# A change to a kernel

A Trainium2 kernel in Tile for eight cores. Each change is traced through the code before it is run; then its result is given, and at the end why.

## The inputs

From the reference program:

~~~python
D_MODEL = 1024
BATCH = 1
SEQ = 512
DEPTH = 2
A_HEADS = 4
A_KDIM = 128
A_VDIM = 128
A_CHUNK = 64
B_GROUPS = 4
B_GDIM = 128
B_CHUNK = 128
C_QHEADS = 8
C_KVHEADS = 2
C_HDIM = 64
C_WINDOW = 128
C_BLOCK = 128
ROPE_THETA = 500000.0
ROPE_DIM = C_HDIM // 4
N_BRANCH = 3
D_FF = 4 * D_MODEL
EPS = 1e-6
A_KW = A_HEADS * A_KDIM
A_VW = A_HEADS * A_VDIM
B_W = B_GROUPS * B_GDIM
C_QW = C_QHEADS * C_HDIM
C_KVW = C_KVHEADS * C_HDIM
BRANCH_W = A_VW
SPLIT_SIZES = (A_KW, A_VW, A_KW, A_KW, A_VW, B_W, B_W, C_QW, C_KVW, C_KVW, N_BRANCH * D_MODEL)
D_IN = sum(SPLIT_SIZES)
kernel_name = 'hybrid_hgrn2_gmlp_swa_encoder'
_drawn_inputs = setup_float32
def setup_float32(seed: int = 0) -> dict:
    key = jax.random.key(0)
    ks = jax.random.split(key, 14)
    f32 = jnp.float32
    def nrm(k, shape, scale):
        return jax.random.normal(k, shape, f32) * scale
    return {
        'x': nrm(ks[0], (BATCH, SEQ, D_MODEL), 1.0),
        'w_in': nrm(ks[1], (DEPTH, D_MODEL, D_IN), D_MODEL ** -0.5),
        'ln1': 1.0 + nrm(ks[2], (DEPTH, D_MODEL), 0.02),
        'lb_logits': nrm(ks[3], (DEPTH, 2, A_KW), 0.5),
        'a_norm': 1.0 + nrm(ks[4], (DEPTH, A_VDIM), 0.02),
        'w_s': nrm(ks[5], (DEPTH, B_GROUPS, B_CHUNK, B_CHUNK), B_CHUNK ** -0.5),
        'b_s': 1.0 + nrm(ks[6], (DEPTH, B_GROUPS, B_CHUNK), 0.1),
        'sink': nrm(ks[7], (DEPTH, C_QHEADS), 0.5),
        'w_br': nrm(ks[8], (DEPTH, N_BRANCH, BRANCH_W, D_MODEL), BRANCH_W ** -0.5),
        'w_out': nrm(ks[9], (DEPTH, D_MODEL, D_MODEL), D_MODEL ** -0.5),
        'ln2': 1.0 + nrm(ks[10], (DEPTH, D_MODEL), 0.02),
        'w_up': nrm(ks[11], (DEPTH, D_MODEL, D_FF), D_MODEL ** -0.5),
        'w_down': nrm(ks[12], (DEPTH, D_FF, D_MODEL), D_FF ** -0.5),
        'final_norm': 1.0 + nrm(ks[13], (D_MODEL,), 0.02),
    }
def setup_float32(seed=0):
    import zlib
    import numpy as np
    out = dict(_drawn_inputs(seed))
    spreads = {}
    factors = {}
    for name, (base, spread) in spreads.items():
        noise = np.random.default_rng([zlib.crc32(name.encode()), seed]).standard_normal(out[name].shape)
        drawn = base * np.exp(spread * noise) if base else spread * noise
        out[name] = jnp.asarray(drawn.astype(out[name].dtype))
    for name, factor in factors.items():
        out[name] = (out[name] * factor).astype(out[name].dtype)
    return out
def setup_inputs():
    return {k: jnp.asarray(v).astype(jnp.bfloat16) for k, v in setup_float32(0).items()}
~~~

## The kernel

This version passes the check below. Parts that the changes do not touch are left out, as marked.

~~~python
import ml_dtypes
import numpy as np
from concourse import bass, mybir
A = mybir.AluOpType
F = mybir.ActivationFunctionType
X = mybir.AxisListType.X
BF = mybir.dt.bfloat16
F32 = mybir.dt.float32
U16 = mybir.dt.uint16
I32 = mybir.dt.int32
GROUPS = [list(range(8))]
EPS = 1e-6
ALL = ("core_a", "core_b", "hbm")
LNEXP = "natural_log_exp_and_others"
def input_shard_spec():
    return {
        "lb_logits": (None, None, ALL),
        "w_s": (None, ("core_a", "core_b"), None, None),
        "b_s": (None, ("core_a", "core_b"), None),
        "sink": (None, ALL),
        "w_up": (None, None, ALL),
        "w_down": (None, ALL, None),
    }
def _constants():
    i = np.arange(128)
    ident = np.eye(128)
# ... lines 27 to 31 left out
    ones = np.ones((128, 128))
# ... lines 33 to 61 left out
def kernel(tc, ins, outs):
    nc = tc.nc
    V, S, T, G = nc.vector, nc.scalar, nc.tensor, nc.gpsimd
# ... lines 65 to 75 left out
    ):
        def psum(name, main=False):
            return pp.tile([128, 512], F32, name=name, tag="main" if main else "side", bufs=5 if main else 3)
        def psum_bf(name, main=False):
            return pp.tile([128, 1024], BF, name=name, tag="main" if main else "side", bufs=5 if main else 3)
        def mm(out, lhsT, rhs, first, last, **kw):
            return T.matmul(out, lhsT=lhsT, rhs=rhs, start=first, stop=last, skip_group_check=True, **kw)
        def busy(n):
            p = psum("busy")
            for _ in range(n):
                mm(p[:], ident, xnow[0][:, 0, :], True, True)
        xnow = [None]
        def bc(ap, n):
            return ap.unsqueeze(2).broadcast_to([ap.shape[0], ap.shape[1], n])
        SYNC = mybir.DependencyInfo(mybir.DependencyClass.Sync, mybir.DependencyReason.DATA)
        def after(inst, *earlier):
            for one in earlier:
                if one is not None:
                    tc.add_manual_dep(inst.ins, one.ins.name, SYNC, reason="pace")
            return inst
        def ld(out, in_, *earlier):
            return after(nc.sync.dma_start(out=out, in_=in_), *earlier)
        class Chain:
            def __init__(self, depth):
                self.depth, self.done, self.todo = depth, [], []
            def add(self, out, in_):
                self.todo.append((out, in_))
            def pump(self, n=None, anchor=None):
                n = len(self.todo) if n is None else n
                for _ in range(min(n, len(self.todo))):
                    prev = self.done[-self.depth] if len(self.done) >= self.depth else None
                    self.done.append(ld(*self.todo.pop(0), prev, anchor))
        x = ins["x"][0]
        NC = 13 * 128 + 2
        cst = cp.tile([128, NC], BF, name="cst")
        xo = sp.tile([64, 1024], BF, name="xo", tag="pr")
        ld(xo[:], x[bass.ds(pid * 64, 64), :])
        ld(cst[:, 0:256], c_packed[:, 0:256])
        ident, ones, perm = cst[:, 0:128], cst[:, 128:256], cst[:, 256:384]
        m_prev, m_next = cst[:, 384:512], cst[:, 512:640]
        MX, MY, MU, MW = [[cst[:, 640 + 256 * n + 128 * d : 768 + 256 * n + 128 * d] for d in range(2)] for n in range(4)]
        MT = cst[:, 1664:1666]
        rows0 = cp.tile([16, 128], BF, name="rows0")
        ld(rows0[:], ins["ln1"][:, :].rearrange("l (k p) -> (l k) p", p=128))
        NR = 30
        rows = cp.tile([NR, 128], BF, name="rows")
# ... lines 122 to 126 left out
        sinks = cp.tile([128, 2], BF, name="sinks")
        w_in = [ins["w_in"][l].rearrange("(k p) n -> p k n", p=128) for l in range(2)]
        W = []
        for l in range(2):
            W.append(
                dict(
                    f=wp.tile([128, 8, 128], BF, name=f"wf{l}", tag="wf"),
                    q=wp.tile([128, 8, 128], BF, name=f"wq{l}", tag="wq"),
                    tm=wp.tile([128, 8, 320], BF, name=f"wtm{l}", tag="wtm"),
                    c=wp.tile([128, 8, 128], BF, name=f"wc{l}", tag="wc"),
                    gz=wp.tile([128, 8, 384], BF, name=f"wgz{l}", tag="wgz"),
                    g=wp.tile([128, 8, 512], BF, name=f"wg{l}", tag="wg"),
                    br=wp.tile([128, 12, 1024], BF, name=f"wbr{l}", tag="wbr"),
                    o=wp.tile([128, 8, 1024], BF, name=f"wo{l}", tag="wo"),
                    up=wp.tile([128, 8, 512], BF, name=f"wup{l}", tag="wup"),
                    dn=wp.tile([128, 4, 1024], BF, name=f"wdn{l}", tag="wdn"),
                    ws=wp.tile([128, 128], BF, name=f"wws{l}"),
                )
            )
        def in_parts(l):
            w, src = W[l], w_in[l]
            h, kv, p64 = (pid // 2) * 128, (pid // 4) * 64, pid * 64
            def part(dst, off, n):
                return dst, src[:, :, bass.ds(off, n)]
            return dict(
                f=[part(w["f"][:, :, 0:64], 1024 + p64, 64), part(w["f"][:, :, 64:128], 1536 + p64, 64)],
                c=[part(w["c"][:, :, 0:64], 3584 + p64, 64), part(w["c"][:, :, 64:128], 4096 + kv, 64)],
                tm=[
                    part(w["tm"][:, :, 0:128], 512 + h, 128),
                    part(w["tm"][:, :, 128:192], 3072 + p64, 64),
                    part(w["tm"][:, :, 192:256], 4224 + kv, 64),
                    part(w["tm"][:, :, 256:320], 2560 + p64, 64),
                ],
                q=[part(w["q"][:, :, 64 * d : 64 * d + 64], p64, 64) for d in range(2)],
                gz=[(w["gz"][:, :, 128 * b : 128 * b + 128], src[:, :, bass.ds(4352 + 1024 * b + pid * 128, 128)]) for b in (0, 2, 1)],
                g=[(w["g"][:, k : k + 2, :], src[:, k : k + 2, 2048:2560]) for k in range(0, 8, 2)],
            )
        def br_parts(l):
            src = ins["w_br"][l].rearrange("b (k p) n -> p (b k) n", p=128)
            return [(W[l]["br"][:, k, :], src[:, k, :]) for b in (2, 1, 0) for k in range(4 * b, 4 * b + 4)]
        def o_parts(l):
            src = ins["w_out"][l].rearrange("(k p) n -> p k n", p=128)
            return [(W[l]["o"][:, k, :], src[:, k, :]) for k in range(8)]
        def up_parts(l):
            src = ins["w_up"][l].rearrange("(k p) n -> p k n", p=128)
            return [(W[l]["up"][:, k : k + 2, :], src[:, k : k + 2, :]) for k in range(0, 8, 2)]
        def dn_parts(l):
            src = ins["w_down"][l].rearrange("(k p) n -> p k n", p=128)
            return [(W[l]["dn"][:, k, :], src[:, k, :]) for k in range(4)]
        S.preload_act_table_set(LNEXP)
        parts = in_parts(0)
# ... lines 178 to 181 left out
        rp = cp.tile([128, 1024], F32, name="rp")
        G.memset(rp[:, 0:512], 1.0)
        G.memset(rp[:, 512:1024], 0.0)
        for lo in (0, 64):
            ld(rp[lo : lo + 16, :], c_rope[lo : lo + 16, :])
        def zeros(name, shape):
            o = cp.tile(shape, BF, name=name)
            G.memset(o[:], 0.0)
            return o
# ... lines 191 to 193 left out
        st = zeros("st", [128, 8, 128])
        qo, ko = zeros("qo", [128, 512]), zeros("ko", [128, 512])
        atd = [zeros("atf", [128, 256]), zeros("atb", [128, 256])]
        onef = cp.tile([128, 128], F32, name="onef")
        G.memset(onef[:], 1.0)
        E_ = mybir.EngineType
        fixed = tc.manual_schedule(engines={E_.PE, E_.Activation, E_.DVE, E_.Pool})
        fixed.__enter__()
        eps = cp.tile([128, 2], F32, name="eps")
        V.memset(eps[:, 0:1], EPS)
        V.memset(eps[:, 1:2], 40.0)
        forty = eps[:, 1:2]
        def rstd_exp(out, ss, scale, p=128):
            S.activation(out=out, in_=ss, func=F.Ln, scale=scale, bias=eps[0:p, 0:1])
            return S.activation(out=out, in_=out, func=F.Exp, scale=-0.5)
        xT = sp.tile([128, 8, 64], F32, name="xT0", tag="xT", bufs=2)
# ... lines 210 to 213 left out
        vec = cp.tile([128, 46], F32, name="vec")
# ... lines 215 to 218 left out
        class Spread:
            def __init__(self, name, which, pieces):
                self.which, self.n, self.sent, self.added = which, 8 // pieces, 0, 0
                self.xn = sp.tile([128, 8, 512], BF, name="xn_" + name, tag="xn")
                self.rsb = sp.tile([128, 512], F32, name="rsb_" + name, tag="rsb")
                self.xw = sp.tile([128, 8, 64], BF, name="xw_" + name, tag="xw")
                self.sq = sp.tile([128, 8, 64], BF, name="sq_" + name, tag="sq")
                self.rs = sp.tile([128, 64], F32, name="rs_" + name, tag="rs")
                self.outs = [self.xn[:], self.rsb[:]]
            def cols(self, c):
                return slice(self.n * c, self.n * c + self.n)
            def piece(self, cc, sem, x_):
                sl = self.cols(self.sent)
                V.tensor_tensor(out=self.xw[:, sl], in0=x_[:, sl], in1=bc(lnw[:, self.which, sl], 64), op=A.mult)
                dst = self.xn[:, sl]
                n = cc.remote_dma_broadcast_einops(dst.rearrange("p k (r f) -> p k r f", r=8), self.xw[:, sl], remote_sem=sem, repeat="R p k f -> S p k R f")
                cc.wait_inc(sem, n, acquire=[dst])
                S.activation(out=self.sq[:, sl], in_=x_[:, sl], func=F.Square)
                self.sent += 1
            def add(self):
                if self.added == 0:
                    self.ss = psum("ss_spread")
                sl = self.cols(self.added)
                for k in range(sl.start, sl.stop):
                    mm(self.ss[:, 0:64], ones, self.sq[:, k, :], k == 0, k == 7)
                self.added += 1
            def scale(self, cc, sem):
                self.made = rstd_exp(self.rs[:], self.ss[:, 0:64], 1.0 / 1024)
                n = cc.remote_dma_broadcast_einops(self.rsb[:].rearrange("p (r f) -> p r f", r=8), self.rs[:], remote_sem=sem, repeat="R p f -> S p R f")
                cc.wait_inc(sem, n, acquire=[self.rsb[:]])
        sent = Spread("l0", 0, 2)
        with tc.collective(replica_groups=GROUPS, shared_outs=sent.outs, sems=3) as cc:
# ... lines 251 to 266 left out
        m_diag = cp.tile([128, 512], U16, name="m_diag")
# ... lines 268 to 278 left out
        sm = cp.tile([128, 16], F32, name="sm")
        V.tensor_copy(sm[:, 0:2], sinks[:])
        V.tensor_scalar(out=sm[:, 2:4], in0=sm[:, 0:2], scalar1=-1.0, scalar2=None, op0=A.mult)
        lb, noml = sm[:, 4:5], sm[:, 6:7]
        V.tensor_tensor(out=lb, in0=vec[:, 40:41], in1=vec[:, 41:42], op=A.subtract)
        V.tensor_scalar(out=lb, in0=lb, scalar1=80.0, scalar2=None, op0=A.min)
        S.activation(out=lb, in_=lb, func=F.Exp)
        V.tensor_scalar(out=lb, in0=lb, scalar1=1.0, scalar2=None, op0=A.add)
        V.reciprocal(out=lb, in_=lb)
        V.tensor_scalar(out=noml, in0=lb, scalar1=1.0, scalar2=None, op0=A.subtract)
        def layer(l, sent, xT, lbB=None):
# ... lines 290 to 294 left out
            def f32t(name, tag=None):
                return sp.tile([128, 512], F32, name=name, tag=tag or name)
            def bft(name):
                return sp.tile([128, 512], BF, name=name)
            def quarters(ap):
                return ap.rearrange("p (i c) -> p i c", i=4)
            def cols(wt, p, k0=0, k1=8):
                for k in range(k0, k1):
                    mm(p[:], wt[:, k, :], xn[:, k, :], k == 0, k == 7)
            yA = sp.tile([128, 8, 64], BF, name="yA")
            yB = sp.tile([128, 8, 64], BF, name="yB")
            yC = sp.tile([128, 8, 64], BF, name="yC")
            tg = sp.tile([128, 3, 8, 64], BF, name="tg")
            stat = sp.tile([128, 8], F32, name="stat")
            stats = sp.tile([128, 8, 8], F32, name="stats")
            rC = sp.tile([128, 8, 64], BF, name="rC")
            rG = sp.tile([128, 3, 8, 64], BF, name="rG")
            rB = sp.tile([128, 8, 64], BF, name="rB")
            rA = sp.tile([128, 8, 64], BF, name="rA")
# ... lines 314 to 322 left out
            def q_out():
                S.activation(out=qb[:], in_=pq[:], func=F.Copy, scale=noml if l else -1.0)
# ... lines 325 to 327 left out
            cc = block.__enter__()
            def a2a(dst, src, k):
                n = cc.remote_dma_broadcast_einops(dst, src, remote_sem=cc.sems[k], rearrange="R p S f -> S p R f")
                cc.wait_inc(cc.sems[k], n, acquire=[dst])
            tms = sp.tile([128, 4, 320], BF, name="tms")
            ptm = {}
            def token_major(i, lo=0, hi=320):
                p = ptm[i] = psum("ptm")
                for k in range(8):
                    mm(p[:, lo:hi], xn[:, k, 128 * i : 128 * i + 128], w["tm"][:, k, lo:hi], k == 0, k == 7)
            def token_out(i, lo=0, hi=320):
                S.activation(out=tms[:, i, lo:hi], in_=ptm[i][:, lo:hi], func=F.Copy, scale=rsT[:, i : i + 1])
            cut_ = 192 if l == 0 else 320
# ... lines 341 to 344 left out
            rsT = sp.tile([128, 4], F32, name="rsT")
# ... lines 346 to 348 left out
            token_major(2, 0, cut_)
            zc = bft("zc")
            def c_proj():
                p = psum("pc", bool(l))
                cols(w["c"], p)
                return p
            if l:
                pc = c_proj()
            cosr, sinr = f32t("cosr"), f32t("sinr")
            G.tensor_tensor(out=cosr[:], in0=rp[:, 0:512], in1=rsb[:], op=A.mult)
            G.tensor_tensor(out=sinr[:], in0=rp[:, 512:1024], in1=rsb[:], op=A.mult)
            e, L1 = f32t("e"), f32t("L1")
            L1b = sp.tile([128, 4, 128], BF, name="L1b")
# ... lines 362 to 364 left out
            for h in range(2):
# ... lines 366 to 372 left out
                else:
                    le = sp.tile([128, 2, 128], F32, name="le", bufs=2)
# ... lines 375 to 383 left out
            def sums(M, name):
                p = psum(name, True)
                for i in range(4):
                    for d in range(2):
                        mm(p[64 * d : 64 * d + 64, 128 * i : 128 * i + 128], L1b[:, i, 64 * d : 64 * d + 64], M[d], True, True)
                return p
# ... lines 390 to 409 left out
            pW = sums(MW, "pW")
            S.activation(out=Ek[:], in_=xx[:], func=F.Exp)
            if l:
                S.copy(out=zc[:], in_=pc[:])
            token_out(3, 0, cut_)
            dec = sp.tile([128, 8], F32, name="dec")
# ... lines 416 to 421 left out
            if l == 0:
# ... lines 423 to 427 left out
            if l == 0:
                pc = c_proj()
                S.copy(out=zc[:], in_=pc[:])
            t1, t2 = bft("t1"), bft("t2")
            av, au = tms[:, :, 128:192], tms[:, :, 256:320]
            gt = sp.tile([128, 4, 64], F32, name="gt")
            G.tensor_tensor(out=gt[:], in0=av, in1=av, op=A.mult)
            G.tensor_tensor(out=t1[:], in0=zc[:], in1=cosr[:], op=A.mult)
            C1 = 0.044715 * 1.5957691216057308
            us = sp.tile([128, 2, 256], F32, name="us")
            gut = us[:, 0].rearrange("p (i c) -> p i c", i=4)
            gub = sp.tile([128, 2, 4, 64], F32, name="gub")
            gv, gu = gub[:, 0], gub[:, 1]
            kd, qd, qi = bft("kd"), bft("qd"), bft("qi")
            def blk(b, lo, hi):
                return pS[b % 2][lo:hi, 128 * (b // 2) : 128 * (b // 2) + 128]
            def chain(n):
                m = 7 - n
                if n == 0:
                    V.tensor_copy(st[0:64, 1, :], blk(0, 0, 64))
                    V.tensor_copy(st[64:128, 6, :], blk(7, 64, 128))
                else:
                    V.scalar_tensor_tensor(out=st[0:64, n + 1, :], in0=st[0:64, n, :], scalar=dec[0:64, n : n + 1], in1=blk(n, 0, 64), op0=A.mult, op1=A.add)
                    V.scalar_tensor_tensor(out=st[64:128, m - 1, :], in0=st[64:128, m, :], scalar=dec[64:128, m : m + 1], in1=blk(m, 64, 128), op0=A.mult, op1=A.add)
            def half(ap, d, h):
                return ap[64 * d : 64 * d + 64, 0:512].rearrange("p (b h t) -> p b h t", h=2, t=32)[:, :, h, :]
# ... lines 454 to 456 left out
            chain(0)
            chain(1)
            chain(2)
            V.scalar_tensor_tensor(out=gt[:], in0=gt[:], scalar=1.0 / 0.044715, in1=av, op0=A.add, op1=A.mult)
            S.activation(out=gt[:], in_=gt[:], func=F.Exp, scale=-C1)
# ... lines 462 to 464 left out
            V.tensor_scalar(out=gt[:], in0=gt[:], scalar1=1e18, scalar2=None, op0=A.min)
# ... lines 466 to 475 left out
            ato = sp.tile([128, 256], BF, name="ato")
# ... lines 477 to 479 left out
            S.activation(out=gt[:], in_=gt[:], func=F.Ln, bias=1.0)
# ... lines 481 to 489 left out
            sqv = sp.tile([128, 4, 64], F32, name="sqv")
            qh = sp.tile([64, 512], BF, name="qh")
            kh = sp.tile([64, 512], BF, name="kh")
            G.tensor_tensor(out=qh[:], in0=t1[0:64, :], in1=t2[0:64, :], op=A.add)
            G.tensor_tensor(out=kh[:], in0=t1[64:128, :], in1=t2[64:128, :], op=A.add)
# ... lines 495 to 500 left out
            def o_part(b, lhsT, rhs, last):
                mm(poA[b % 2][:, 64 * (b // 2) : 64 * (b // 2) + 64], lhsT, rhs, False, last)
# ... lines 503 to 508 left out
            V.tensor_tensor(out=gv, in0=gt[:], in1=av, op=A.mult)
            S.activation(out=sqv[:], in_=gv, func=F.Square)
            for n in range(4, 7):
                chain(n)
            V.tensor_reduce(out=stat[:, 0:4], in_=gv, axis=X, op=A.add)
            V.tensor_reduce(out=stat[:, 4:8], in_=sqv[:], axis=X, op=A.add)
            n = cc.remote_dma_broadcast_einops(stats[:], stat[:], remote_sem=cc.sems[0], repeat="R p f -> S p R f")
            cc.wait_inc(cc.sems[0], n, acquire=[stats[:]])
# ... lines 517 to 526 left out
            v8 = lambda ap: ap.rearrange("p (s f) -> p s f", s=8)
            pgz, gx = {}, {}
            def gate_mm(b, h):
                if h == 0:
                    pgz[b] = psum("pgz")
                cols(w["gz"][:, :, 128 * b : 128 * b + 128], pgz[b], 4 * h, 4 * h + 4)
            def gate_in(b):
                gx[b] = sp.tile([128, 512], F32, name="gtmp", bufs=2)
                V.tensor_tensor(out=gx[b][:], in0=pgz[b][:], in1=rsb[:], op=A.mult)
            def gate_out(b):
                S.activation(out=tg[:, b], in_=v8(gx[b][:]), func=F.Tanh, scale=0.5)
                a2a(rG[:, b], tg[:, b], (2, 5, 6)[b])
            wsT = sp.tile([128, 128], BF, name="wsT")
# ... lines 540 to 546 left out
            mx = sp.tile([128, 24], F32, name="mx")
            pr = sp.tile([128, 4, 384], BF, name="pr", tag="pr")
            pT = sp.tile([128, 4, 384], BF, name="pT")
# ... lines 550 to 561 left out
            def soft(n0):
                two = slice(n0, n0 + 2)
                for n in (n0, n0 + 1):
                    V.reduce_max(out=mx[:, n : n + 1], in_=psc[n][:, 0 : (spans[n][1] - spans[n][0]) * 128], axis=X)
                V.tensor_tensor(out=mx[:, 4 + n0 : 6 + n0], in0=mx[:, two], in1=mx[:, 20 + n0 : 22 + n0], op=A.mult)
                V.tensor_scalar(out=mx[:, 4 + n0 : 6 + n0], in0=mx[:, 4 + n0 : 6 + n0], scalar1=nsink, scalar2=None, op0=A.min)
                for n in (n0, n0 + 1):
                    nk = (spans[n][1] - spans[n][0]) * 128
                    S.activation(out=pr[:, n, 0:nk], in_=psc[n][:, 0:nk], func=F.Exp, scale=mx[:, 16 + n : 17 + n], bias=mx[:, 4 + n : 5 + n], accum_out=mx[:, 8 + n : 9 + n])
            def turn_p(n, eng):
                lo, hi = spans[n]
                nk = (hi - lo) * 128
                t = psum_bf("ptr", True)
                for b in range(hi - lo):
                    T.transpose(t[:, 128 * b : 128 * b + 128], pr[:, n, 128 * b : 128 * b + 128], ident)
                (S.copy if eng is S else V.tensor_copy)(out=pT[:, n, 0:nk], in_=t[:, 0:nk])
            zg = sp.tile([128, 256], F32, name="zg")
            V.tensor_tensor(out=quarters(zg[:]), in0=quarters(pg[:, 0:256]), in1=rs[:].unsqueeze(1).broadcast_to([128, 4, 64]), op=A.mult)
            S.activation(out=us[:, 1], in_=zg[:], func=F.Exp, scale=-1.0)
            V.scalar_tensor_tensor(out=gut, in0=gut, scalar=1.0 / 0.044715, in1=au, op0=A.add, op1=A.mult)
            S.activation(out=us[:, 0], in_=us[:, 0], func=F.Exp, scale=-C1)
# ... lines 583 to 585 left out
            soft(2)
            ms = sp.tile([128, 16], F32, name="ms")
# ... lines 588 to 593 left out
            V.tensor_scalar(out=us[:], in0=us[:], scalar1=1e18, scalar2=None, op0=A.min)
            S.activation(out=mx[:, 12:16], in_=mx[:, 4:8], func=F.Exp, bias=sink)
            turn_p(0, V)
            turn_p(1, V)
            turn_p(2, S)
            turn_p(3, S)
            V.tensor_tensor(out=mx[:, 8:12], in0=mx[:, 8:12], in1=mx[:, 12:16], op=A.add)
            V.reciprocal(out=mx[:, 8:12], in_=mx[:, 8:12])
            oa = sp.tile([128, 4, 64], F32, name="oa")
            oaf = oa[:].rearrange("p h f -> p (h f)")
            va = rA[:].rearrange("p (h two) f -> p h two f", two=2)
            G.tensor_tensor(out=oa[:], in0=va[:, :, 0, :], in1=va[:, :, 1, :], op=A.add)
            sqa = sp.tile([128, 4, 64], BF, name="sqa")
            S.activation(out=y, in_=var, func=F.Ln, bias=eps[:, 0:1])
            S.activation(out=y, in_=y, func=F.Exp, scale=-0.5)
            S.activation(out=us[:], in_=us[:], func=F.Ln, bias=1.0)
            S.activation(out=us[:], in_=us[:], func=F.Exp, scale=-1.0)
            S.activation(out=sqa[:], in_=oa[:], func=F.Square)
            gate_in(0)
# ... lines 613 to 618 left out
            vn = sp.tile([128, 4, 64], BF, name="vn")
# ... lines 620 to 629 left out
            psa = psum("psa", True)
            mm(psa[:, 0:256], ones, sqa[:], True, True)
# ... lines 632 to 634 left out
            rsa = sp.tile([128, 256], F32, name="rsa")
            S.activation(out=rsa[:], in_=psa[:, 0:256], func=F.Ln, scale=1.0 / 128, bias=eps[:, 0:1])
            S.activation(out=rsa[:], in_=rsa[:], func=F.Exp, scale=-0.5)
# ... lines 638 to 641 left out
            gate_mm(1, 1)
            V.tensor_copy(yB[:], v8(t[:, 0:512]))
            a2a(rB[:], yB[:], 3)
            gate_in(2)
            V.tensor_tensor(out=oaf, in0=oaf, in1=zg[:], op=A.mult)
            ya = sp.tile([128, 4, 64], BF, name="ya")
            V.scalar_tensor_tensor(out=ya[:].rearrange("p h f -> p (h f)"), in0=oaf, scalar=anorm, in1=rsa[:], op0=A.mult, op1=A.mult)
            gate_out(0)
            gate_out(2)
# ... lines 651 to 653 left out
            def pair_sum(src, name):
                o = sp.tile([128, 4, 64], BF, name=name)
                v = src[:].rearrange("p (h two) f -> p h two f", two=2)
                V.tensor_tensor(out=o[:], in0=v[:, :, 0, :], in1=v[:, :, 1, :], op=A.add)
                return o
# ... lines 659 to 668 left out
            for b in (0, 2, 1):
                m = sp.tile([128, 8, 64], BF, name=f"mg{b}")
                V.scalar_tensor_tensor(out=m[:], in0=rG[:, b], scalar=1.0, in1=v8(pbr[b][:]), op0=A.add, op1=A.mult)
                mg[b] = m
            mT = sp.tile([128, 8, 64], BF, name="mT")
            V.tensor_tensor(out=mT[:], in0=mg[0][:], in1=mg[2][:], op=A.add)
            V.tensor_tensor(out=mT[:], in0=mT[:], in1=mg[1][:], op=A.add)
            x2 = sp.tile([128, 8, 64], F32, name="x2", tag="L1")
            xh = sp.tile([128, 8, 64], BF, name="xh")
            xa = sp.tile([128, 8, 512], BF, name="xa")
            po = psum("pout")
            with tc.collective(replica_groups=GROUPS, shared_outs=[xa[:]], sems=4) as cc:
                for c in range(4):
                    sl = slice(2 * c, 2 * c + 2)
                    for j in range(2 * c, 2 * c + 2):
                        for k in range(8):
                            mm(po[:, 64 * j : 64 * j + 64], w["o"][:, k, 128 * j : 128 * j + 128], mT[:, k, :], k == 0, k == 7)
                    V.scalar_tensor_tensor(out=x2[:, sl], in0=po[:, 128 * c : 128 * c + 128].rearrange("p (j f) -> p j f", j=2), scalar=0.5, in1=xT[:, sl], op0=A.mult, op1=A.add)
# ... lines 687 to 689 left out
                    )
                    cc.wait_inc(cc.sems[c], n, acquire=[xa[:, sl]])
            pu = [psum(f"pu{n}", True) for n in range(4)]
            sq2 = sp.tile([128, 8, 64], BF, name="sq2", tag="sq")
            S.activation(out=sq2[:], in_=x2[:], func=F.Square)
            r2 = sp.tile([128, 64], F32, name="r2")
# ... lines 696 to 707 left out
            hh = sp.tile([128, 4, 512], BF, name="hh", tag="pr")
            for n in range(4):
                rl = sp.tile([128, 512], BF, name="rl", tag="le", bufs=2)
                S.activation(out=rl[:], in_=pu[n][:], func=F.Relu)
                V.tensor_tensor(out=hh[:, n, :], in0=rl[:], in1=rl[:], op=A.mult)
            if l == 0:
                parts = in_parts(1)
                for key in ("f", "q", "tm", "c", "gz"):
# ... lines 716 to 718 left out
            x3 = sp.tile([128, 8, 64], F32, name="x3", tag="xT", bufs=2)
            rda = sp.tile([128, 4, 8, 128], BF, name="rda")
# ... lines 721 to 724 left out
            for c in range(4):
                dsend = sp.tile([128, 8, 2, 64], BF, name=f"ds{c}", tag="gtmp", bufs=2)
# ... lines 727 to 732 left out
                n = cc.remote_dma_broadcast_einops(rda[:, c], dsend[:].rearrange("p s j f -> p s (j f)"), remote_sem=cc.sems[c], rearrange="R p S f -> S p R f")
                cc.wait_inc(cc.sems[c], n, acquire=[rda[:, c]])
            def finish(c):
                psr = psum("psr", True)
                for r in range(8):
                    mm(psr[:, 0:128], ident, rda[:, c, r, :], r == 0, r == 7)
                sl = slice(2 * c, 2 * c + 2)
                V.tensor_tensor(out=x3[:, sl], in0=psr[:, 0:128].rearrange("p (j f) -> p j f", j=2), in1=r2[:].unsqueeze(1).broadcast_to([128, 2, 64]), op=A.mult)
                V.tensor_tensor(out=x3[:, sl], in0=x3[:, sl], in1=x2[:, sl], op=A.add)
            if nxt:
                for c in range(4):
                    finish(c)
                    nxt.piece(cc, cc.sems[4 + c], x3)
# ... lines 746 to 750 left out
                for one_ in parts["g"] + br_parts(1) + o_parts(1) + up_parts(1) + dn_parts(1):
# ... lines 752 to 755 left out
            t = psum_bf("fint")
            pss = psum("fss")
            xw = sp.tile([128, 8, 64], BF, name="xw_fin", tag="xw")
            sq = sp.tile([128, 8, 64], BF, name="sq_fin", tag="sq")
            def turn(c):
                for k in (2 * c, 2 * c + 1):
                    mm(pss[0:64, 0:1], sq[:, k, :], ones[:, 0:1], k == 0, k == 7)
                    T.transpose(t[0:64, 128 * k : 128 * k + 128], xw[:, k, :], ident)
# ... lines 764 to 771 left out
            rf = sp.tile([64, 1], F32, name="rf")
            rstd_exp(rf[:], pss[0:64, 0:1], 1.0 / 1024, 64)
            fo = sp.tile([64, 4, 256], BF, name="fo", tag="e")
            fa = wp.tile([64, 4, 8, 256], BF, name="fa", tag="wbr")
            with tc.collective(replica_groups=GROUPS, shared_outs=[fa[:]], sems=4) as cc:
                for c in range(4):
                    piece = t[0:64, 256 * c : 256 * c + 256]
# ... lines 779 to 782 left out
                    n = cc.remote_dma_broadcast_einops(fa[:, c], fo[:, c, :], remote_sem=cc.sems[c], repeat="R p f -> S p R f")
                    cc.wait_inc(cc.sems[c], n, acquire=[fa[:, c]])
            for c in range(4):
                ld(outs[0][0][:, 256 * c : 256 * c + 256].rearrange("(r p) f -> p r f", r=8), fa[:, c])
        sent, x3 = layer(0, sent, xT)
        dlb = cp.tile([128, 128], F32, name="dlb")
        V.tensor_scalar(out=dlb[:], in0=ident, scalar1=lb, scalar2=None, op0=A.mult)
        plb = psum("plb")
        mm(plb[:, 0:128], onef[:], dlb[:], True, True)
        lbB = cp.tile([128, 128], F32, name="lbB")
        S.copy(out=lbB[:], in_=plb[:, 0:128])
# ... lines 794 to 796 left out
~~~

## The check

Each version is built for the chip and then run in the instruction-level simulator with its race detector on. The run must end, and the outputs must be finite and agree with the reference within bounds. A version can fail by a data race, a semaphore race, a deadlock, NaN or inf, wrong values, a read of memory that it has not written, or a refusal by the build. The simulator fills memory that was never written with NaN and refuses most reads of bytes that still belong to an earlier tile. Tile gives a tile its slot at its first write; tiles of one tag take their slots in the order in which the code first writes them, while other ready work may be reordered; a deadlock over slots is found when the kernel is built.

## Change 1, to the kernel above

~~~diff
--- before.py
+++ after.py
@@ -80,10 +80,10 @@
             return pp.tile([128, 1024], BF, name=name, tag="main" if main else "side", bufs=5 if main else 3)
         def mm(out, lhsT, rhs, first, last, **kw):
             return T.matmul(out, lhsT=lhsT, rhs=rhs, start=first, stop=last, skip_group_check=True, **kw)
-        def busy(n):
+        def busy(n, src=None):
             p = psum("busy")
             for _ in range(n):
-                mm(p[:], ident, xnow[0][:, 0, :], True, True)
+                mm(p[:], ident, xnow[0][:, 0, :] if src is None else src, True, True)
         xnow = [None]
         def bc(ap, n):
             return ap.unsqueeze(2).broadcast_to([ap.shape[0], ap.shape[1], n])
@@ -348,12 +348,6 @@
             token_major(1, 0, cut_)
             token_major(2, 0, cut_)
             zc = bft("zc")
-            def c_proj():
-                p = psum("pc", bool(l))
-                cols(w["c"], p)
-                return p
-            if l:
-                pc = c_proj()
             cosr, sinr = f32t("cosr"), f32t("sinr")
             G.tensor_tensor(out=cosr[:], in0=rp[:, 0:512], in1=rsb[:], op=A.mult)
             G.tensor_tensor(out=sinr[:], in0=rp[:, 512:1024], in1=rsb[:], op=A.mult)
@@ -409,8 +403,6 @@
             Ek, Ed, Wx, E1 = bft("Ek"), bft("Ed"), bft("Wx"), bft("E1")
             pW = sums(MW, "pW")
             S.activation(out=Ek[:], in_=xx[:], func=F.Exp)
-            if l:
-                S.copy(out=zc[:], in_=pc[:])
             token_out(3, 0, cut_)
             dec = sp.tile([128, 8], F32, name="dec")
             S.activation(out=dec[:], in_=pD[:, 0:8], func=F.Exp, scale=-1.0)
@@ -419,50 +411,46 @@
                 for j in range(2):
                     mm(pS[j][:, 128 * i : 128 * i + 128], ksT[64 * j : 64 * j + 64, 128 * i : 128 * i + 128], vA[64 * j : 64 * j + 64, i, :], True, True)
             S.activation(out=Wx[:], in_=pW[:], func=F.Exp, scale=-1.0)
+            def blk(b, lo, hi):
+                return pS[b % 2][lo:hi, 128 * (b // 2) : 128 * (b // 2) + 128]
+            S.copy(st[0:64, 1, :], blk(0, 0, 64))
+            S.copy(st[64:128, 6, :], blk(7, 64, 128))
             if l == 0:
                 cols(w["q"], pq)
                 q_out()
             S.activation(out=Ed[:], in_=xx[:], func=F.Exp, scale=-1.0)
             pU = sums(MU, "pU")
             S.activation(out=E1[:], in_=pU[:], func=F.Exp, scale=-1.0)
-            if l == 0:
-                pc = c_proj()
-                S.copy(out=zc[:], in_=pc[:])
+            pc = psum("pc")
+            cols(w["c"], pc)
+            S.copy(out=zc[:], in_=pc[:])
             t1, t2 = bft("t1"), bft("t2")
             av, au = tms[:, :, 128:192], tms[:, :, 256:320]
             gt = sp.tile([128, 4, 64], F32, name="gt")
             G.tensor_tensor(out=gt[:], in0=av, in1=av, op=A.mult)
-            G.tensor_tensor(out=t1[:], in0=zc[:], in1=cosr[:], op=A.mult)
             C1 = 0.044715 * 1.5957691216057308
             us = sp.tile([128, 2, 256], F32, name="us")
             gut = us[:, 0].rearrange("p (i c) -> p i c", i=4)
             gub = sp.tile([128, 2, 4, 64], F32, name="gub")
             gv, gu = gub[:, 0], gub[:, 1]
             kd, qd, qi = bft("kd"), bft("qd"), bft("qi")
-            def blk(b, lo, hi):
-                return pS[b % 2][lo:hi, 128 * (b // 2) : 128 * (b // 2) + 128]
             def chain(n):
                 m = 7 - n
-                if n == 0:
-                    V.tensor_copy(st[0:64, 1, :], blk(0, 0, 64))
-                    V.tensor_copy(st[64:128, 6, :], blk(7, 64, 128))
-                else:
-                    V.scalar_tensor_tensor(out=st[0:64, n + 1, :], in0=st[0:64, n, :], scalar=dec[0:64, n : n + 1], in1=blk(n, 0, 64), op0=A.mult, op1=A.add)
-                    V.scalar_tensor_tensor(out=st[64:128, m - 1, :], in0=st[64:128, m, :], scalar=dec[64:128, m : m + 1], in1=blk(m, 64, 128), op0=A.mult, op1=A.add)
+                V.scalar_tensor_tensor(out=st[0:64, n + 1, :], in0=st[0:64, n, :], scalar=dec[0:64, n : n + 1], in1=blk(n, 0, 64), op0=A.mult, op1=A.add)
+                V.scalar_tensor_tensor(out=st[64:128, m - 1, :], in0=st[64:128, m, :], scalar=dec[64:128, m : m + 1], in1=blk(m, 64, 128), op0=A.mult, op1=A.add)
             def half(ap, d, h):
                 return ap[64 * d : 64 * d + 64, 0:512].rearrange("p (b h t) -> p b h t", h=2, t=32)[:, :, h, :]
             V.tensor_tensor(out=kd[:], in0=pk[:, 0:512], in1=Ek[:], op=A.mult)
             for d in range(2):
                 V.tensor_tensor(out=half(ko, d, d), in0=half(pk, d, d), in1=half(Wx, d, d), op=A.mult)
-            chain(0)
             chain(1)
             chain(2)
-            V.scalar_tensor_tensor(out=gt[:], in0=gt[:], scalar=1.0 / 0.044715, in1=av, op0=A.add, op1=A.mult)
-            S.activation(out=gt[:], in_=gt[:], func=F.Exp, scale=-C1)
             for d in range(2):
                 V.tensor_tensor(out=half(qo, d, 1 - d), in0=half(qb, d, 1 - d), in1=half(Wx, d, 1 - d), op=A.mult)
             V.tensor_tensor(out=qd[:], in0=qb[:], in1=Ed[:], op=A.mult)
-            V.tensor_scalar(out=gt[:], in0=gt[:], scalar1=1e18, scalar2=None, op0=A.min)
+            V.scalar_tensor_tensor(out=gt[:], in0=gt[:], scalar=1.0 / 0.044715, in1=av, op0=A.add, op1=A.mult)
+            S.activation(out=gt[:], in_=gt[:], func=F.Exp, scale=-C1)
+            G.tensor_scalar(out=gt[:], in0=gt[:], scalar1=1e18, scalar2=None, op0=A.min)
             pO = psum("pO", True)
             for b in range(8):
                 i, j = b // 2, b % 2
@@ -477,6 +465,7 @@
             S.copy(out=ato[:], in_=pO[:, 0:256])
             psw = psum("psw")
             mm(psw[:], perm, zc[:], True, True)
+            G.tensor_tensor(out=t1[:], in0=zc[:], in1=cosr[:], op=A.mult)
             S.activation(out=gt[:], in_=gt[:], func=F.Ln, bias=1.0)
             S.activation(out=gt[:], in_=gt[:], func=F.Exp, scale=-1.0)
             swb = bft("swb")
@@ -491,7 +480,8 @@
             qh = sp.tile([64, 512], BF, name="qh")
             kh = sp.tile([64, 512], BF, name="kh")
             G.tensor_tensor(out=qh[:], in0=t1[0:64, :], in1=t2[0:64, :], op=A.add)
-            G.tensor_tensor(out=kh[:], in0=t1[64:128, :], in1=t2[64:128, :], op=A.add)
+            G.tensor_tensor(out=gv, in0=gt[:], in1=av, op=A.mult)
+            S.activation(out=sqv[:], in_=gv, func=F.Square)
             chain(3)
             for d in range(2):
                 V.copy_predicated(atd[d][:], m_diag[:, 256 * d : 256 * d + 256], pd[d][:, 0:256])
@@ -506,14 +496,8 @@
                 for at in (ato, atd[0], atd[1]):
                     o_part(b, vA[tk, i, :], at[tk, 64 * i : 64 * i + 64], False)
             V.tensor_tensor(out=qi[:], in0=qb[:], in1=E1[:], op=A.mult)
-            V.tensor_tensor(out=gv, in0=gt[:], in1=av, op=A.mult)
-            S.activation(out=sqv[:], in_=gv, func=F.Square)
             for n in range(4, 7):
                 chain(n)
-            V.tensor_reduce(out=stat[:, 0:4], in_=gv, axis=X, op=A.add)
-            V.tensor_reduce(out=stat[:, 4:8], in_=sqv[:], axis=X, op=A.add)
-            n = cc.remote_dma_broadcast_einops(stats[:], stat[:], remote_sem=cc.sems[0], repeat="R p f -> S p R f")
-            cc.wait_inc(cc.sems[0], n, acquire=[stats[:]])
             for b in (3, 4, 2, 5, 1, 6, 0, 7):
                 o_part(b, st[:, b, :], qi[:, 64 * b : 64 * b + 64], True)
             for j in range(2):
@@ -524,6 +508,7 @@
                     op=A.mult,
                 )
             a2a(rA[:], yA[:], 4)
+            V.tensor_tensor(out=kh[:], in0=t1[64:128, :], in1=t2[64:128, :], op=A.add)
             v8 = lambda ap: ap.rearrange("p (s f) -> p s f", s=8)
             pgz, gx = {}, {}
             def gate_mm(b, h):
@@ -578,12 +563,35 @@
             zg = sp.tile([128, 256], F32, name="zg")
             V.tensor_tensor(out=quarters(zg[:]), in0=quarters(pg[:, 0:256]), in1=rs[:].unsqueeze(1).broadcast_to([128, 4, 64]), op=A.mult)
             S.activation(out=us[:, 1], in_=zg[:], func=F.Exp, scale=-1.0)
-            V.scalar_tensor_tensor(out=gut, in0=gut, scalar=1.0 / 0.044715, in1=au, op0=A.add, op1=A.mult)
-            S.activation(out=us[:, 0], in_=us[:, 0], func=F.Exp, scale=-C1)
             gate_mm(0, 0)
             gate_mm(0, 1)
             soft(0)
+            V.tensor_reduce(out=stat[:, 0:4], in_=gv, axis=X, op=A.add)
+            V.tensor_reduce(out=stat[:, 4:8], in_=sqv[:], axis=X, op=A.add)
+            n = cc.remote_dma_broadcast_einops(stats[:], stat[:], remote_sem=cc.sems[0], repeat="R p f -> S p R f")
+            cc.wait_inc(cc.sems[0], n, acquire=[stats[:]])
+            oa = sp.tile([128, 4, 64], F32, name="oa")
+            oaf = oa[:].rearrange("p h f -> p (h f)")
+            va = rA[:].rearrange("p (h two) f -> p h two f", two=2)
+            G.tensor_tensor(out=oa[:], in0=va[:, :, 0, :], in1=va[:, :, 1, :], op=A.add)
+            sqa = sp.tile([128, 4, 64], BF, name="sqa")
             soft(2)
+            S.activation(out=sqa[:], in_=oa[:], func=F.Square)
+            S.activation(out=mx[:, 12:16], in_=mx[:, 4:8], func=F.Exp, bias=sink)
+            psa = psum("psa", True)
+            mm(psa[:, 0:256], ones, sqa[:], True, True)
+            V.scalar_tensor_tensor(out=gut, in0=gut, scalar=1.0 / 0.044715, in1=au, op0=A.add, op1=A.mult)
+            turn_p(0, V)
+            turn_p(1, V)
+            turn_p(2, S)
+            turn_p(3, S)
+            S.activation(out=us[:, 0], in_=us[:, 0], func=F.Exp, scale=-C1)
+            rsa = sp.tile([128, 256], F32, name="rsa")
+            S.activation(out=rsa[:], in_=psa[:, 0:256], func=F.Ln, scale=1.0 / 128, bias=eps[:, 0:1])
+            S.activation(out=rsa[:], in_=rsa[:], func=F.Exp, scale=-0.5)
+            V.tensor_tensor(out=mx[:, 8:12], in0=mx[:, 8:12], in1=mx[:, 12:16], op=A.add)
+            V.reciprocal(out=mx[:, 8:12], in_=mx[:, 8:12])
+            V.tensor_scalar(out=us[:], in0=us[:], scalar1=1e18, scalar2=None, op0=A.min)
             ms = sp.tile([128, 16], F32, name="ms")
             mean, var, sq_, y = ms[:, 0:4], ms[:, 4:8], ms[:, 8:12], ms[:, 12:16]
             V.tensor_reduce(out=ms[:, 0:8], in_=stats[:].rearrange("p r c -> p c r"), axis=X, op=A.add)
@@ -591,31 +599,17 @@
             V.tensor_tensor(out=sq_, in0=mean, in1=mean, op=A.mult)
             V.tensor_tensor(out=var, in0=var, in1=sq_, op=A.subtract)
             V.tensor_scalar(out=var, in0=var, scalar1=0.0, scalar2=None, op0=A.max)
-            V.tensor_scalar(out=us[:], in0=us[:], scalar1=1e18, scalar2=None, op0=A.min)
-            S.activation(out=mx[:, 12:16], in_=mx[:, 4:8], func=F.Exp, bias=sink)
-            turn_p(0, V)
-            turn_p(1, V)
-            turn_p(2, S)
-            turn_p(3, S)
-            V.tensor_tensor(out=mx[:, 8:12], in0=mx[:, 8:12], in1=mx[:, 12:16], op=A.add)
-            V.reciprocal(out=mx[:, 8:12], in_=mx[:, 8:12])
-            oa = sp.tile([128, 4, 64], F32, name="oa")
-            oaf = oa[:].rearrange("p h f -> p (h f)")
-            va = rA[:].rearrange("p (h two) f -> p h two f", two=2)
-            G.tensor_tensor(out=oa[:], in0=va[:, :, 0, :], in1=va[:, :, 1, :], op=A.add)
-            sqa = sp.tile([128, 4, 64], BF, name="sqa")
+            S.activation(out=us[:], in_=us[:], func=F.Ln, bias=1.0)
+            S.activation(out=us[:], in_=us[:], func=F.Exp, scale=-1.0)
             S.activation(out=y, in_=var, func=F.Ln, bias=eps[:, 0:1])
             S.activation(out=y, in_=y, func=F.Exp, scale=-0.5)
-            S.activation(out=us[:], in_=us[:], func=F.Ln, bias=1.0)
-            S.activation(out=us[:], in_=us[:], func=F.Exp, scale=-1.0)
-            S.activation(out=sqa[:], in_=oa[:], func=F.Square)
-            gate_in(0)
             gate_mm(2, 0)
             pq_ = psum("pvo", True)
             for n, (lo, hi) in enumerate(spans):
                 for b in range(lo, hi):
                     mm(pq_[:, 64 * n : 64 * n + 64], pT[:, n, 128 * (b - lo) : 128 * (b - lo) + 128], tms[:, b, 192:256], b == lo, b == hi - 1)
             V.tensor_tensor(out=ycp[:, :, bass.ds(par, 64)], in0=quarters(pq_[:, 0:256]), in1=bc(mx[:, 8:12], 64), op=A.mult)
+            gate_in(0)
             vn = sp.tile([128, 4, 64], BF, name="vn")
             for i in range(4):
                 V.tensor_scalar(out=vn[:, i, :], in0=gv[:, i, :], scalar1=mean[:, i : i + 1], scalar2=y[:, i : i + 1], op0=A.subtract, op1=A.mult)
@@ -627,27 +621,22 @@
             a2a(rC[:], yC[:], 1)
             pm = psum("pm", True)
             mm(pm[:, 0:256], wsT[:], vn[:], True, True)
-            psa = psum("psa", True)
-            mm(psa[:, 0:256], ones, sqa[:], True, True)
             gate_mm(1, 0)
             G.tensor_tensor(out=gu, in0=gut, in1=au, op=A.mult)
             G.tensor_tensor(out=zg[:], in0=zg[:], in1=us[:, 1], op=A.mult)
-            rsa = sp.tile([128, 256], F32, name="rsa")
-            S.activation(out=rsa[:], in_=psa[:, 0:256], func=F.Ln, scale=1.0 / 128, bias=eps[:, 0:1])
-            S.activation(out=rsa[:], in_=rsa[:], func=F.Exp, scale=-0.5)
             V.scalar_tensor_tensor(out=ybp[:, :, bass.ds(par, 64)], in0=pm[:, 0:256].rearrange("p (i c) -> p i c", i=4), scalar=bs, in1=gu, op0=A.add, op1=A.mult)
             t = psum_bf("ybt", True)
             for i in range(4):
                 T.transpose(t[:, 128 * i : 128 * i + 128], ybp[:, i, :], ident)
+            gate_out(0)
             gate_mm(1, 1)
+            gate_in(2)
             V.tensor_copy(yB[:], v8(t[:, 0:512]))
             a2a(rB[:], yB[:], 3)
-            gate_in(2)
+            gate_out(2)
             V.tensor_tensor(out=oaf, in0=oaf, in1=zg[:], op=A.mult)
             ya = sp.tile([128, 4, 64], BF, name="ya")
             V.scalar_tensor_tensor(out=ya[:].rearrange("p h f -> p (h f)"), in0=oaf, scalar=anorm, in1=rsa[:], op0=A.mult, op1=A.mult)
-            gate_out(0)
-            gate_out(2)
             gate_in(1)
             gate_out(1)
             block.__exit__(None, None, None)
@@ -676,14 +665,14 @@
             x2 = sp.tile([128, 8, 64], F32, name="x2", tag="L1")
             xh = sp.tile([128, 8, 64], BF, name="xh")
             xa = sp.tile([128, 8, 512], BF, name="xa")
-            po = psum("pout")
             with tc.collective(replica_groups=GROUPS, shared_outs=[xa[:]], sems=4) as cc:
                 for c in range(4):
                     sl = slice(2 * c, 2 * c + 2)
+                    po = psum("pout")
                     for j in range(2 * c, 2 * c + 2):
                         for k in range(8):
-                            mm(po[:, 64 * j : 64 * j + 64], w["o"][:, k, 128 * j : 128 * j + 128], mT[:, k, :], k == 0, k == 7)
-                    V.scalar_tensor_tensor(out=x2[:, sl], in0=po[:, 128 * c : 128 * c + 128].rearrange("p (j f) -> p j f", j=2), scalar=0.5, in1=xT[:, sl], op0=A.mult, op1=A.add)
+                            mm(po[:, 64 * (j % 2) : 64 * (j % 2) + 64], w["o"][:, k, 128 * j : 128 * j + 128], mT[:, k, :], k == 0, k == 7)
+                    V.scalar_tensor_tensor(out=x2[:, sl], in0=po[:, 0:128].rearrange("p (j f) -> p j f", j=2), scalar=0.5, in1=xT[:, sl], op0=A.mult, op1=A.add)
                     V.tensor_tensor(out=xh[:, sl], in0=x2[:, sl], in1=bc(lnw[:, 2 + l, sl], 64), op=A.mult)
                     n = cc.remote_dma_broadcast_einops(
                         xa[:, sl].rearrange("p k (r f) -> p k r f", r=8), xh[:, sl], remote_sem=cc.sems[c], repeat="R p k f -> S p k R f"
@@ -712,7 +701,7 @@
                 V.tensor_tensor(out=hh[:, n, :], in0=rl[:], in1=rl[:], op=A.mult)
             if l == 0:
                 parts = in_parts(1)
-                for key in ("f", "q", "tm", "c", "gz"):
+                for key in ("f", "q", "tm", "c"):
                     for one in parts[key]:
                         loads.add(*one)
                 loads.pump(anchor=made)
@@ -742,25 +731,27 @@
             if nxt:
                 for c in range(4):
                     finish(c)
+                    if c in (1, 2):
+                        busy(5, hh[:, 0, :])
                     nxt.piece(cc, cc.sems[4 + c], x3)
                     if c:
                         nxt.add()
                 nxt.add()
                 nxt.scale(cc, cc.sems[8])
                 block.__exit__(None, None, None)
-                for one_ in parts["g"] + br_parts(1) + o_parts(1) + up_parts(1) + dn_parts(1):
+                for one_ in parts["g"] + parts["gz"] + br_parts(1) + o_parts(1) + up_parts(1) + dn_parts(1):
                     loads.add(*one_)
                 loads.pump(anchor=nxt.made)
                 return nxt, x3
             block.__exit__(None, None, None)
-            t = psum_bf("fint")
+            ft = [psum_bf("fint0"), psum_bf("fint1")]
             pss = psum("fss")
             xw = sp.tile([128, 8, 64], BF, name="xw_fin", tag="xw")
             sq = sp.tile([128, 8, 64], BF, name="sq_fin", tag="sq")
             def turn(c):
                 for k in (2 * c, 2 * c + 1):
                     mm(pss[0:64, 0:1], sq[:, k, :], ones[:, 0:1], k == 0, k == 7)
-                    T.transpose(t[0:64, 128 * k : 128 * k + 128], xw[:, k, :], ident)
+                    T.transpose(ft[c % 2][0:64, 128 * k : 128 * k + 128], xw[:, k, :], ident)
             for c in range(4):
                 finish(c)
                 if c:
@@ -775,7 +766,7 @@
             fa = wp.tile([64, 4, 8, 256], BF, name="fa", tag="wbr")
             with tc.collective(replica_groups=GROUPS, shared_outs=[fa[:]], sems=4) as cc:
                 for c in range(4):
-                    piece = t[0:64, 256 * c : 256 * c + 256]
+                    piece = ft[c % 2][0:64, 256 * c : 256 * c + 256]
                     if c % 2:
                         S.activation(out=fo[:, c, :], in_=piece, func=F.Copy, scale=rf[:])
                     else:
~~~

### Trace

**1. The diff, hunk by hunk.**
- `busy(n, src=None)`: optional moving operand; side PSUM tile "busy".
- `c_proj` and layer 1's early main-tag "pc" go. Both layers now use a side-tag `pc` after `pU`.
- `chain(0)` becomes two `S.copy` calls into `st`, with `blk` defined earlier.
- `gt` operations are delayed, and the 1e18 clamp moves to `G`. `t1` follows `psw`.
- `gv` moves to `G`, `kh` to `V`. The `stat` reductions and stats send (sem 0) follow `soft(0)`.
- `oa`, `sqa`, `psa`, `rsa` and the `mx` sum move earlier; the `us[:, 0]` exponential moves later.
- `gate_in`/`gate_out` are interleaved differently (tag "gtmp", bufs 2; sems 2, 5, 6).
- `po` becomes one side tile per `c`, columns 0:128.
- `gz` of layer 1 loads after `g`.
- `busy(5, hh[:, 0, :])` at `c` 1 and 2.
- `fint` becomes two side tiles, alternating by `c % 2`.

**2. First state copies.** `S.copy(st[0:64, 1, :], blk(0, 0, 64))` reads `pS[0][0:64, 0:128]`. `blk(7, 64, 128)` reads `pS[1][64:128, 384:512]`, since 7 % 2 = 1 and 7 // 2 = 3. Both blocks are written by the `mm(pS[j]...)` loop above. `chain(1)` then forms `st[0:64, 2]` from `st[0:64, 1]`, and with m = 6 forms `st[64:128, 5]` from `st[64:128, 6]`. `chain(3)` has m = 4: it reads slots 3 and 4 and writes 4 and 3, on disjoint halves. `chain(6)` has m = 1 and writes slots 7 and 0. Are `st[0:64, 0]` and `st[64:128, 7]` ever written? Neither old nor new code writes them; `zeros("st", ...)` supplies them. ScalarE may read PSUM and write bf16 to SBUF, and the vector read of `st` is a tracked dependency across engines.

**3. The late `pc`.** Does anything read `zc` before its new write in layer 1? The first printed readers are `mm(psw[:], perm, zc[:], ...)` and `t1`, both later. The tile leaves the main tag and enters side, as layer 0 already does at this very place. Its slot returns at `S.copy(out=zc[:], in_=pc[:])`, before `psw` needs one. The declaration of `pS` is left out, but the side demand at this point in layer 1 takes the form layer 0 already has, and main demand drops by one.

**4. The `gt` path.** Program order is: G square, V `scalar_tensor_tensor`, S Exp, G min, S Ln, S Exp, G `gv`, S Square. Each consumer stands below its producer, so the fixed engine orders create no data cycle. The new G operands `gt`, `av`, `gv` are all SBUF, so the Trainium skill's PSUM page, which bars GpSimd from PSUM, is respected. `qh` on G waits for `t2`, which the left-out lines before it produce. Could G operations see stale bytes from another Q7 core? `t1`, `gt` and `gv` are read on the partitions where they were written.

**5. `kh` on the vector engine.** Inputs are `t1[64:128, :]` and `t2[64:128, :]`, both starting in quadrant 2, so the skill's VectorE hang condition for two SBUF inputs in different quadrants is not met. Output `kh` starts at partition 0 with 64 rows and 512 columns, matching. `t1` comes from G, with a tracked dependency. A read of `kh` in the left-out lines between the old and new places would break this; in the printed lines the score tiles `psc` are first read by `soft`, after `pr` and `pT` are declared, so the write likely comes first. The exact score matmuls are left out.

**6. Stats and collective order.** The sends now run rA (4), then stats (0), then rC (1), rG0 (2), rB (3), rG2 (6), rG1 (5). Can two sends share a semaphore within the block? The seven indices 0 to 6 are distinct, so no wait can be met by another send. Can cores wait on one another in a ring? `oa` waits for rA, which every core sends before reaching `oa`; the vector `ms` reduction waits for stats, which every core sends after `soft(0)`, with no arrival of this block's sends required first. `stat[:, 0:4]` reads `gv` and `stat[:, 4:8]` reads `sqv`, and nothing rewrites them between.

**7. The softmax block.** After `soft(2)`, columns 4:8 and 8:12 of `mx` are complete. The Exp into 12:16 precedes the addition and reciprocal, and `ycp` reads 8:12 afterwards. `us[:, 1]` is exponentiated earlier and `us[:, 0]` after `turn_p(3, S)`; the clamp over all of `us`, then Ln and Exp, follow both. `gu` and `zg` read `us` later still. Inputs and clamp stay the same, so no new overflow appears.

**8. PSUM slots with the early `psa`.** Does `psa` plus four "ptr" tiles exceed main's 5? Live: `psa` 1, and at worst four `t` tiles, 5 in all; each `t` is also released by its own copy. The `psc` tiles are last read in `soft(2)`, above the first write of `psa`. `psa` is released by the Ln into `rsa`, before `pvo`. No new tile waits on a reader below itself.

**9. Gate tiles.** `pgz[0]` now lives past `gate_mm(2, 0)`, so two side tiles are held. `gate_in(0)` frees the first before `gate_mm(1, 0)`; then `pgz[2]` and `pgz[1]` make two. `gate_in(2)` follows `gate_mm(1, 1)` and precedes `gate_in(1)`. For "gtmp" the sequence is in 0, out 0, in 2, out 2, in 1, out 1, so at most one is live of two. A third side tile in the left-out lines there would still fit.

**10. `po` per chunk.** c = 0 has j = 0, 1 at columns 0:64 and 64:128. c = 1 has j = 2, 3, again 0 and 64. c = 3 has j = 6, 7, the same. Does j = 1's start flag spoil j = 0? It clears bits, not data, as the PSUM page states, and j = 0 has finished its eight accumulations. The vector reader takes 0:128 in j order. The fourth `po` needs the first's release, and that reader stands earlier.

**11. `busy` and the `gz` loads.** `hh[:, 0, :]` is [128, 512] bf16, written at n = 0 of the Relu loop. The result tile is [128, 512] fp32, one bank. At c = 1 `ss_spread` is not yet open; at c = 2 it and "busy" take two of three side slots. "busy" is never read, so it frees after its matmuls. `parts["gz"]` is a list and is assigned in the same `l == 0` call. `wgz` is overwritten after layer 0's last `gate_mm`, and layer 1 reads it under the new write's dependency.

**12. Final transposes.** `turn(c)` writes columns 256c to 256c+255 of `ft[c % 2]`; c = 3 reaches 768:1024, within 1024 bf16. `piece` reads exactly those from the same tile, so nothing unwritten is read. Side slots: `fss`, `fint0`, `fint1`, exactly three. Does anything printed take a fourth? `finish` uses main ("psr"), and `rf`, `fo`, `fa` are SBUF. The loop interior and the lines between the Square into `sq2` and `hh` are partly left out; a side tile still held, or a `busy` call inside the loop, could deadlock, but no printed line shows one.

**13. Weighing.** No fault was found. The riskiest new access is the trio of side tiles in the final stage, closed by `psum("psr", True)` keeping `finish` on main. Next is the moved `kh`, closed by its write preceding the softmax inputs. The forecast is that every moved read still finds its producer above it, slots suffice, and the values are unchanged.

Verdict before the run: it passes the check (chance of passing: 83 in 100).

### Result

The version passed the check.

## Why change 1 passed

A near version deadlocked:

~~~text
concourse.bass_interp.DeadlockException: Deadlock detected!
Tile xn_l1_1131 (needed by I-1136, InstRemoteDMABroadcastHostgenTriggerAnt from kernel.py::713) is waiting for a slot of tag 'xn' of pool 'work' (bufs=1); all of that tag's slots are held by xn_l0_197.
Tile ds2_1168 (needed by I-1174, InstTensorCopy from kernel.py::721) is waiting for a slot of tag 'gtmp' of pool 'work' (bufs=2); all of that tag's slots are held by ds0_1138, ds1_1153.
Tile pdn_1190 (needed by I-1191, InstMatmult from kernel.py::82) is waiting for a slot of tag 'side' of pool 'psum' (bufs=3); all of that tag's slots are held by pdn_1169, pdn_1175, pdn_1184.
[cut]
~~~

From that version to this one:

~~~diff
--- before.py
+++ after.py
@@ -81,8 +81,8 @@
         def mm(out, lhsT, rhs, first, last, **kw):
             return T.matmul(out, lhsT=lhsT, rhs=rhs, start=first, stop=last, skip_group_check=True, **kw)
-        def busy(n):
+        def busy(n, src=None):
             p = psum("busy")
             for _ in range(n):
-                mm(p[:], ident, xnow[0][:, 0, :], True, True)
+                mm(p[:], ident, xnow[0][:, 0, :] if src is None else src, True, True)
         xnow = [None]
         def bc(ap, n):
@@ -733,5 +733,5 @@
                     finish(c)
                     if c in (1, 2):
-                        busy(5)
+                        busy(5, hh[:, 0, :])
                     nxt.piece(cc, cc.sems[4 + c], x3)
                     if c:
~~~

The place most likely to break was `busy` inside the `nxt` loop. The new layer's `xn` needs its slot before that loop begins: the message puts the need at kernel.py line 713, eight lines above the `ds` copy at line 721, in a left-out line just before the `dsend` loop, where the collective is probably opened. Tag "xn" has one slot, so the old layer's tile must have had its last reader by then.

In the near version `busy(5)` reads `xnow[0][:, 0, :]` at c = 1 and c = 2, below that line in program order. Which tile `xnow[0]` holds is set in left-out lines, but the message fits the layer 0 one: `xn_l1_1131` waits for a slot of 'xn' (bufs=1) held by `xn_l0_197`. The matmuls that would free it stand below the instruction that needs it. The "gtmp" and "side" waits in the message are likely consequences.

Here the call is `busy(5, hh[:, 0, :])`. `hh` is written in the Relu loop beforehand, and the next "pr" tile in the printed lines is layer 1's `pr`, well after the last `busy`. So no read of the old `xn` remains in the loop.

The deciding rule is the one in the check, and the message agrees with it: a slot is given at the tile's first write, and a tag's slots are finite. The near version was stopped by Tile while building, so no program existed.

On a chip. No chip run of this version is shown, and a pass in the simulator leaves that open.

The trace in hindsight. The forecast was right, but the reasons were incomplete. Step 11 came nearest: it established when `hh` is written and that side slots suffice. It never asked what a `busy` reading `xnow[0]` would do to tag "xn", or how long `hh` holds "pr". Step 13 then named the final side tiles as the riskiest access.

One false step: step 9's "at most one is live of two" holds only for program order. `gate_in(2)` on the vector engine may run before the ScalarE Tanh of `gate_out(0)` ends, so two can be live, which bufs=2 allows.

Steps 3, 5, 9 and 12 leaned on left-out lines; the pass settles, for the simulator, their doubts over `pS`, early reads of `kh`, side tiles near the gates and the final stage.

To carry over. When filler work is put at or below the place where the next tile of a one-slot tag first needs its slot, check that its operand is not the old tile of that tag, and that the operand's own slot is not wanted before the filler's last read.
